# A change to a kernel

A Trainium2 kernel in raw Bass. Each change is traced through the code before it is run; then its result is given, and at the end why.

## The inputs

From the reference program:

~~~python
D_MODEL = 1024
BATCH = 1
SEQ = 256
DEPTH = 2
GRID_W = 64
CTX_LEN = 256
N_MIXERS = 3
N_MOD = 9
FFN_HIDDEN = 256 * ((8 * D_MODEL + 767) // 768)
FFN_RESIDUAL = 0.5
DN_HEAD_DIM = 128
DN_HEADS = D_MODEL // DN_HEAD_DIM
DN_CONV = 5
DN_CHUNK = 64
SWA_HEAD_DIM = 64
SWA_HEADS = D_MODEL // SWA_HEAD_DIM
SWA_KV_HEADS = SWA_HEADS // 4
WINDOW = 128
ATTN_BLOCK = 128
RET_HEADS = 4
RET_QK_DIM = D_MODEL // RET_HEADS
RET_V_DIM = 2 * RET_QK_DIM
RET_CHUNK = 128
ROPE_BASE = 10000.0
EPS = 1e-6
DEPTH_2 = 1
MEM_LEN = 256
NEG_INF = -1e30
CONV_DIM = D_MODEL
CONV_KERNEL = 31
SSD_INNER = 2 * D_MODEL
SSD_HEAD_DIM = 64
SSD_HEADS = SSD_INNER // SSD_HEAD_DIM
SSD_GROUPS = 4
SSD_STATE = 128
SSD_CONV = 4
SSD_CHUNK = 128
SSD_XBC = SSD_INNER + 2 * SSD_GROUPS * SSD_STATE
ATTN_HEADS = 16
ATTN_KV_HEADS = 4
ATTN_HEAD_DIM = 64
ATTN_DIM = ATTN_HEADS * ATTN_HEAD_DIM
ATTN_KV_DIM = ATTN_KV_HEADS * ATTN_HEAD_DIM
ATTN_WINDOW = 128
REL_BUCKETS = 32
REL_MAX_DIST = 128
XATTN_HEADS = 4
def setup_inputs(seed=0):
    out = dict(first_inputs(seed))
    for name, value in second_inputs(seed + 1).items():
        if name != "x":
            out[name + "_2"] = value
    return out
def setup_inputs(seed=0):
    import zlib
    import numpy as np
    out = dict(_drawn_inputs(seed))
    spreads = {}
    factors = {'norm_g': 5.744,
     'dn_o_gain': 8.0,
     'swa_q_gain': 8.0,
     'swa_k_gain': 8.0,
     'swa_sink': 8.0,
     'rel_table_2': 28.777,
     'norm_mix_2': 4.604,
     'gate_bias_2': 31.88,
     'conv_dw_b_2': 31.827,
     'conv_ln_g_2': 39.525,
     'conv_ln_b_2': 184.73,
     'ssd_conv_b_2': 32.759,
     'ssd_D_2': 200.0,
     'ssd_norm_g_2': 30.564,
     'attn_q_norm_2': 8.0,
     'attn_k_norm_2': 8.0,
     'attn_sinks_2': 200.0,
     'norm_xattn_2': 8.0,
     'norm_mem_2': 8.0,
     'xattn_q_norm_2': 8.0,
     'xattn_k_norm_2': 8.0,
     'norm_mlp_2': 14.176}
    for name, (base, spread) in spreads.items():
        noise = np.random.default_rng([zlib.crc32(name.encode()), seed]).standard_normal(out[name].shape)
        drawn = base * np.exp(spread * noise) if base else spread * noise
        out[name] = __import__('jax').numpy.asarray(drawn.astype(out[name].dtype))
    for name, factor in factors.items():
        out[name] = (out[name] * factor).astype(out[name].dtype)
    return out
~~~

## The kernel

This version passes the check below. Parts that the changes do not touch are left out, as marked.

~~~python
from contextlib import ExitStack
import concourse.bass as bass
from concourse import mybir
F32 = mybir.dt.float32
F32R = mybir.dt.float32r
ACT = mybir.ActivationFunctionType
ALU = mybir.AluOpType
AX_X = mybir.AxisListType.X
P = 128
D = 1024
KT = D // P
CTX, LAT = 256, 256
TOK = CTX + LAT
FFN = 2816
FT = FFN // P
EPS = 1e-6
BANK = 512
# ... lines 18 to 24 stand in the diff
DN_HEADS = D // P
ORDER = ((0, 1, 2, 3), (1, 0, 3, 2))
INNER, GROUPS = 16, 4
class Progress:
    def __init__(self, sem, steps, counted):
        self.sem, self.steps, self.counted, self.count = sem, steps, counted, 0
    def mark(self, *names):
        self.count += 1
        for name in names:
            assert self.steps.setdefault(name, self.count) == self.count, f"two steps are called {name}"
        return self.sem, 1
    def after(self, *name):
        if name not in self.steps:
            assert not self.counted, f"nothing makes {name}"
            return self.sem, 1
        return self.sem, self.steps[name]
# ... lines 41 to 71 left out
class Kit:
    def __init__(self, nc, ctx, dram, steps, counted):
        self.nc, self.dram, self.counted = nc, dram, counted
        sem = lambda name: ctx.enter_context(nc.semaphore(name))
        self.PE, self.AC, self.DV, self.PO = (
# ... lines 77 to 83 stand in the diff
        f = lambda name, *shape, dtype=F32: ctx.enter_context(nc.sbuf_tensor(name, [P, *shape], dtype))
# ... lines 85 to 91 stand in the diff
            at = 0
            for n, shape in PACKS[name]:
# ... lines 94 to 97 left out
        self.cond32 = f("cond32", KT, 32)
        self.mod, self.scale, self.gate = f("mod", 288), f("scale", 2, 3, 16), f("gate", 2, 3, 16)
# ... lines 100 to 108 left out
    def places(self):
        at = self.at
        r = lambda name, kb, *shape: at(name, int(kb * KB), *shape, dtype=F32R)
        f = lambda name, kb, *shape: at(name, int(kb * KB), *shape)
        self.n_hi, self.n_lo = r("normed_hi", 0, KT, TOK), r("normed_lo", 16, KT, TOK)
        self.work = f("norm_work", 32, KT, TOK)
# ... lines 115 to 121 stand in the diff
        self.dg = {n: f("dn_" + n, 133 + .25 * m, 64) for m, n in enumerate(("g", "beta", "gc", "eg_neg", "ekd", "ea"))}
        self.o_hi, self.o_lo = r("dn_o_hi", 32, KT, TOK), r("dn_o_lo", 48, KT, TOK)
# ... lines 124 to 134 left out
        self.vnew, self.vnd, self.S = ([f(f"dn_{n}{d}", 120 + m + .5 * d, P) for d in range(2)] for m, n in enumerate(("vnew", "vnd", "state")))
# ... lines 136 to 156 left out
        self.cme, self.st = f("ssd_cme", 10, 3, 2, P), f("ssd_st", 15, 2, P)
# ... lines 158 to 168 left out
def feed_act(k, act, limit):
    F = k.F
    while F.hi_made < limit:
# ... lines 172 to 175 left out
        k.nc.scalar.activation(k.WH[:, u % SLOTS, :], k.W[:, u % LANDS, :], ACT.Copy).then_inc(*k.AC.mark(("unit hi", u)))
        F.hi_made += 1
def feed_pool(k, pool, limit):
    F = k.F
    while F.lo_made < limit:
        u = F.lo_made
        pool.wait_ge(*k.AC.after("unit hi", u))
# ... lines 183 to 190 left out
def tile_parts(k, pe, stream, tile, width=P):
    per = 1024 // width
    u, at = k.F.base[stream] + tile // per, tile % per * width
# ... lines 194 to 196 left out
def linear(k, pe, st, stream, n_tiles, depth, x, tokens, freed, ready=None, first=1, beside=None, banks=4):
# ... lines 198 to 201 left out
        mm = three(nc, k.B[n % banks][:, 0:tokens], w, x(d), d == 0, d == depth - 1)
# ... lines 203 to 214 left out
    for d in range(depth):
        if ready is not None and ready(d) is not None:
            pe.wait_ge(*ready(d))
        for n in range(first):
            one(n, d)
    for n in range(first):
        if beside is not None:
            beside(n)
    for n in range(first, n_tiles):
        begin(n)
        for d in range(depth):
# ... lines 226 to 246 stand in the diff
    nc = k.nc
    if u % 4 < 3:
# ... lines 249 to 255 stand in the diff
def ada_act(k, act, u):
    act.wait_ge(*k.PE.after("ada acc", u))
    if u % 4 < 3:
        return
    if u >= 4:
        act.wait_ge(*k.PE.after("ada turned", u - 4))
    k.nc.scalar.activation(k.pieces[:], k.B[6][:, 0:256], ACT.Copy).then_inc(*k.AC.mark(("ada piece", u)))
def ada_dve(k, dve, u):
    nc = k.nc
    if u % 4 < 3:
        return
    dve.wait_ge(*k.PE.after("ada turned", u))
# ... lines 268 to 297 stand in the diff
        act.wait_ge(*ready)
    if d >= 2:
        act.wait_ge(*k.PE.after(st, "stat", d - 2))
    k.nc.scalar.activation(k.sq[:, d % 2, 0:tokens], src, ACT.Square).then_inc(*k.AC.mark((st, "sq", d)))
def stat_pe(k, pe, st, d, tokens, bank=4):
    pe.wait_ge(*k.AC.after(st, "sq", d))
    for c in range(tokens // P):
        mm = k.nc.tensor.matmul(ck(k.B[bank], c), k.sq[:, d % 2, c * P:(c + 1) * P], k.C["ones"],
                                start=d == 0 and c == 0, stop=d == KT - 1, skip_group_check=True)
    mm.then_inc(*k.PE.mark((st, "stat", d)))
def busy_pe(k, n, bank=6):
    for _ in range(n):
        k.nc.tensor.matmul(k.B[bank][:, 0:256], k.C["ident"], k.C["cond_pack"][:, 0:256], start=True, stop=True)
# ... lines 311 to 316 left out
        if not last and st not in QUIET:
            busy_pe(k, 1)
    mm.then_inc(*k.PE.mark((st, "stat", KT - 1)))
def sums_act(k, act, st, d, src, ready):
    tokens = src.shape[-1]
    act.wait_ge(*ready)
# ... lines 323 to 326 left out
def sums_dve(k, dve, st, d, tokens):
# ... lines 328 to 331 left out
    k.nc.vector.tensor_tensor(s, s, k.sq[:, d % 2, 0:tokens], ALU.add).then_inc(*k.DV.mark((st, "sum", d)))
def rms_act(k, act, st, tokens, bank=4):
# ... lines 334 to 336 left out
    k.nc.scalar.activation(k.rms[:, 0:n], sums, ACT.Sqrt, scale=1.0 / D, bias=k.C["eps"]).then_inc(*k.AC.mark((st, "rms")))
QUIET = ("norm00", "norm xattn")
def spread_pe(k, pe, st, tokens, bank=5):
    if st not in QUIET:
# ... lines 341 to 343 left out
        mm = k.nc.tensor.transpose(k.B[bank][:, c * P:(c + 1) * P], k.rr[:, c:c + 1].to_broadcast([P, P]), k.C["ident"])
    mm.then_inc(*k.PE.mark((st, "spread")))
    if st not in QUIET:
        busy_pe(k, BUSY[tokens])
BUSY = {TOK: 7, LAT: 4}
def norm_act(k, act, st, work, hi, parts, when=None):
    if when is not None:
        act.wait_ge(*when)
    for d in range(KT):
        act.wait_ge(*k.DV.after(st, "x", d))
        for n, (a, b, scale, shift) in enumerate(parts):
            k.nc.scalar.activation(hi(d)[:, a:b], work(d)[:, a:b], ACT.Identity, scale=scale(d),
                                   bias=shift(d) if shift else 0.0).then_inc(*k.AC.mark(*([(st, "hi", d)] if n == len(parts) - 1 else [])))
# ... lines 357 to 360 left out
def norm_x_dve(k, dve, st, d, src, work, tokens, bank=5):
# ... lines 362 to 364 left out
def norm_z_dve(k, dve, st, d, work, parts):
    dve.wait_ge(*k.AC.after(st, "hi", d))
    for n, (a, b, scale, shift) in enumerate(parts):
        k.nc.vector.tensor_scalar(work(d)[:, a:b], work(d)[:, a:b], scale(d), shift(d) if shift else None, ALU.mult,
                                  *((ALU.add,) if shift else ())).then_inc(*k.DV.mark(*([(st, "z", d)] if n == len(parts) - 1 else [])))
def norm_dve(k, dve, st, src, work, tokens, parts, bank=5):
# ... lines 371 to 376 left out
def norm_pool(k, pool, st, work, hi, lo):
    for d in range(KT):
        pool.wait_ge(*k.DV.after(st, "z", d))
        k.nc.gpsimd.tensor_tensor(lo(d), work(d), hi(d).bitcast(F32), ALU.subtract).then_inc(*k.PO.mark((st, "lo", d)))
def modulated(k, l, n, first=0):
    col = lambda c: lambda d: k.scale[:, l, n, 2 * d + c:2 * d + c + 1]
    shift = lambda c: lambda d: k.mod[:, ((l * 9 + n * 3) * KT + d) * 2 + c:((l * 9 + n * 3) * KT + d) * 2 + c + 1]
    return [(a - first, b - first, col(c), shift(c)) for c, (a, b) in enumerate(((0, CTX), (CTX, TOK))) if b > first]
def gated(k, l, n):
# ... lines 386 to 398 stand in the diff
        feed_act(k, act, k.F.ahead(stream, max(n + 1, 2) * KT))
        if n % 2 == 0:
            act.wait_ge(*k.PE.after(st, "acc", n))
            if p >= 2:
                act.wait_ge(*k.DV.after(st, "lo", p - 2))
            nc.scalar.activation(k.sil[:, p % 2, 0:tokens], k.B[n % 4][:, 0:tokens], ACT.Silu).then_inc(*k.AC.mark((st, "silu", p)))
# ... lines 405 to 414 stand in the diff
        dve.wait_ge(*k.PE.after(st, "acc", 2 * p + 1))
        dve.wait_ge(*k.AC.after(st, "silu", p))
# ... lines 417 to 426 stand in the diff
    def freed(n):
        if n >= 4:
            return k.DV.after(st, "ev", n - 4)
        return k.DV.after(up, "raw", FT - 2 + n // 2) if n % 2 else k.AC.after(up, "silu", FT - 2 + n // 2)
    return freed
def down_ready(k, up):
    return lambda d: k.DV.after(up, "lo", max(d, FT - 3)) if d in (0, FT - 2, FT - 1) else None
def out_pe(k, pe, st, stream, depth, x, tokens, freed, ready, stat=None, first=1, beside=None, late=False):
    def after(n):
        if beside is not None:
            beside(n)
    linear(k, pe, st, stream, KT, depth, x, tokens, freed, ready, first=first, beside=after)
    if stat and not late:
        sums_pe(k, pe, stat, tokens)
def out_act(k, act, st, stream, depth, tokens, stat=None, first=1):
# ... lines 442 to 445 left out
def out_dve(k, dve, st, tokens, gate=None, stat=None):
    nc = k.nc
    first = TOK - tokens
    for n in range(KT):
# ... lines 450 to 452 left out
        if gate is None:
            x = k.X[:, n, first:TOK]
            nc.vector.tensor_tensor(x, x, k.B[n % 4][:, 0:tokens], ALU.add).then_inc(*k.DV.mark((st, "ev", n)))
        else:
            for c, (a, b) in enumerate(((0, CTX), (CTX, TOK))):
                if b > first:
                    x = k.X[:, n, a:b]
                    nc.vector.scalar_tensor_tensor(x, k.B[n % 4][:, a - first:b - first], gate(n, c), x, ALU.mult,
# ... lines 461 to 467 stand in the diff
def column(t, n):
    return t[:, n:n + 1]
def by_head(t, h):
    return lambda a: t[:, a * 8 + h:a * 8 + h + 1]
def delta_pe(k, pe):
    nc, st = k.nc, "dn"
# ... lines 474 to 478 left out
    def beside(n):
        m = n - 3
        if 0 <= m < 16:
            pe.wait_ge(*k.AC.after(st, "sq", m))
            for c in range(CHUNKS):
# ... lines 484 to 490 stand in the diff
                mm = nc.tensor.transpose(k.B[5][:, c * 32:(c + 1) * 32], k.abt[0:32, c * P:(c + 1) * P], k.C["ident"][0:32, 0:32])
# ... lines 492 to 508 left out
                    mm = nc.tensor.transpose(ck(k.B[bank], c), column(k.rr, m * 4 + c).to_broadcast([P, P]), k.C["ident"])
# ... lines 510 to 512 left out
def delta_act(k, act):
    nc, st = k.nc, "dn"
    B, dg, tmp = k.B, k.dg, k.ab_tmp
    ab = B[5][:, 0:128].rearrange("p (x w h) -> p x w h", w=2, h=8)
    for n in range(DN_TILES):
# ... lines 518 to 545 left out
                nc.scalar.activation(k.rms[:, 0:64], B[4][:, 0:64], ACT.Sqrt, bias=k.C["eps"]).then_inc(*k.AC.mark((st, "rms")))
        else:
# ... lines 548 to 554 stand in the diff
    x = bank[:, 0:tokens].rearrange("p (s t) -> p s t", s=seqs)
    y = y.rearrange("p (s t) -> p s t", s=seqs)
    if before is not None:
        dve.wait_ge(*before)
# ... lines 559 to 561 left out
    for j in others:
# ... lines 563 to 566 left out
        nc.vector.scalar_tensor_tensor(y[:, :, a:b], x[:, :, a + shift:b + shift], taps[:, j:j + 1], y[:, :, a:b], ALU.mult,
                                       ALU.add).then_inc(*k.DV.mark(last))
def delta_dve(k, dve):
    nc, st = k.nc, "dn"
    B, dg, tmp, C = k.B, k.dg, k.ab_tmp, k.C
    ab = B[5][:, 0:128].rearrange("p (x w h) -> p x w h", w=2, h=8)
    eights = lambda t: t.rearrange("p (x h) -> p x h", h=8)
    for n in range(1, DN_TILES):
# ... lines 575 to 579 left out
        if m == 1:
            dve.wait_ge(*k.PE.after(st, "ab"))
            nc.vector.tensor_tensor(eights(tmp[:, 0]), ab[:, :, 0, :], eights(C["dn_dt_bias"]), ALU.add).then_inc(*k.DV.mark((st, "x")))
            dve.wait_ge(*k.DV.after(st, "x"))
            nc.vector.scalar_tensor_tensor(tmp[:, 1], tmp[:, 0], -1.0, tmp[:, 0], ALU.mult, ALU.max).then_inc(*k.DV.mark((st, "|x|")))
        if m == 2:
            dve.wait_ge(*k.AC.after(st, "ln"))
            nc.vector.scalar_tensor_tensor(tmp[:, 3], tmp[:, 0], 0.0, tmp[:, 2], ALU.max, ALU.add).then_inc(*k.DV.mark((st, "softplus")))
# ... lines 588 to 592 left out
            dve.wait_ge(*k.DV.after(st, "gc"))
            nc.vector.tensor_tensor(dg["ekd"][:], B[5][:, 192:256], dg["gc"][:], ALU.subtract).then_inc(*k.DV.mark((st, "to end")))
# ... lines 595 to 601 stand in the diff
        if m >= QKV:
            for j in (m - QKV, m - QKV + 8):
# ... lines 604 to 608 left out
        mm = k.nc.tensor.matmul(ck(bank, c), lhs[:, c, :], rhs[:, c, :], start=True, stop=True)
# ... lines 610 to 619 left out
        for rows, to in which:
# ... lines 621 to 625 left out
        mm = k.nc.tensor.matmul(bank[to, c * 64:c * 64 + 64], lhs(c), rhs(c), start=True, stop=True)
# ... lines 627 to 629 left out
        mm = k.nc.tensor.transpose(ck(bank, c), src(c), k.C["ident"])
# ... lines 631 to 647 left out
    for bank, rhs, name, d in ((k.B[6], kh, "kk", 0), (k.B[7], qh, "kq", 1)):
# ... lines 649 to 693 left out
        mm = nc.tensor.matmul(ck(k.B[2 + d], c), k.Y[d][:, c, :], k.vtok[i % 2][:, c, :], start=c == 0, stop=True,
                              skip_group_check=True)
# ... lines 696 to 726 left out
        mm = k.nc.tensor.matmul(k.B[5][:, 256 + 64 * c:320 + 64 * c], ck(k.osq, c), k.C["ones"][:, 0:64], start=True, stop=True)
# ... lines 728 to 737 left out
        levels, after = i < DN_HEADS, i + 1 < DN_HEADS
# ... lines 739 to 768 left out
def heads_pool(k, pool):
    nc = k.nc
    ident = k.level[:, 2 * SMALL, :].unsqueeze(1).to_broadcast([P, CHUNKS, BLK])
    def masks(i, d):
# ... lines 773 to 786 left out
        nc.gpsimd.tensor_tensor(y[:], ident, y[:], ALU.subtract).then_inc(*k.PO.mark(("head", i, "y0", d)))
# ... lines 788 to 812 left out
def heads_act(k, act):
    nc, B, dg = k.nc, k.B, k.dg
# ... lines 815 to 850 left out
        at = slice(4 * (i + 1 - n), 4 * (i + 1))
# ... lines 852 to 858 left out
        levels, after = i < DN_HEADS, i + 1 < DN_HEADS
# ... lines 860 to 905 left out
    for i in range(DN_HEADS):
        act.wait_ge(*k.DV.after("head", i, "out"))
        nc.scalar.activation(k.o_hi[:, i, :], k.z[:, i, :], ACT.Copy).then_inc(*k.AC.mark(("head", i, "o hi")))
def heads_dve(k, dve):
    nc, B, dg, C = k.nc, k.B, k.dg, k.C
    w4 = lambda t: flat(t[:])
    per_chunk = lambda t, c, d, i: column(t, (c * 2 + d) * 8 + i)
    def differences(i, d):
# ... lines 914 to 916 left out
        for c in range(CHUNKS):
            nc.vector.scalar_tensor_tensor(k.qkt[i % 3][d][:, c, :], ck(B[6 + d], c), column(dg["gc"], (d * 4 + c) * 8 + i),
                                           C["behind"][:, d, :], ALU.subtract, ALU.add).then_inc(*k.DV.mark(("head", i, "dd", d, c)))
# ... lines 920 to 976 left out
        levels, after = i < DN_HEADS, i + 1 < DN_HEADS
# ... lines 978 to 1032 left out
        at = slice(16 * half, 16 * half + 16)
# ... lines 1034 to 1048 left out
        self.st, self.q, self.keys, self.v, (self.o_hi, self.o_lo) = st, q, keys, v, o
        self.sc, self.pt, self.cols = sc, pt, cols
        self.n_tokens, self.first, self.blocks = n_tokens, first, blocks
# ... lines 1052 to 1058 left out
        mm = k.nc.tensor.matmul(k.B[bank][:, at + 2 * c:at + 2 * c + 2], k.sq[:, n % 2, c * P:(c + 1) * P], sel,
                                start=True, stop=True)
# ... lines 1061 to 1066 left out
            mm = k.nc.tensor.matmul(half(k.B[bank], hh)[:, to + c * P:to + (c + 1) * P], r, k.C["ident"], start=True, stop=True)
    mm.then_inc(*k.PE.mark((st, name + " spread", n)))
def window_project_pe(k, pe, w, ready, before):
    nc, st, x = k.nc, w.st, w.x
# ... lines 1071 to 1078 left out
    linear(k, pe, st + " k", w.streams[0], 2, KT, lambda d: [t[:, d, 0:w.n_tokens] for t in x], w.n_tokens,
           before, ready, first=2)
# ... lines 1081 to 1134 left out
    nc, st = k.nc, w.st
    kt, qt = w.n_tokens // P, LAT // P
    def square(name, n, tile):
        tokens = tile.shape[-1]
# ... lines 1139 to 1172 left out
    nc, st, C = k.nc, w.st, k.C
# ... lines 1174 to 1212 left out
    nc, st = k.nc, w.st
# ... lines 1214 to 1220 left out
            mm = nc.tensor.transpose(k.B[4 + x % 2][:, blk(t)], w.sc[:, n % 2, x, blk(t)], k.C["ident"])
# ... lines 1222 to 1225 left out
        at = (2 * (n // 4) + hh) * HEAD
# ... lines 1227 to 1249 left out
    nc, st = k.nc, w.st
# ... lines 1251 to 1273 left out
    nc, st = k.nc, w.st
# ... lines 1275 to 1327 left out
    for at in range(KT):
# ... lines 1329 to 1398 left out
    nc.vector.tensor_tensor(k.merged[:, n, :], k.merged[:, n, :], gate, ALU.add).then_inc(*k.DV.mark((st, "add", n)))
def beside_pe(k, pe, j):
    n = j % KT
    stream, st, hi, lo = ("w_attn_out", "attn out", k.o2_hi, k.o2_lo) if j < KT else ("w_conv_out", "conv out", k.cv_hi, k.cv_lo)
# ... lines 1403 to 1411 left out
        mm = three(k.nc, k.B[2][:, 0:LAT], tile_parts(k, pe, stream, t), (hi[:, d, :], lo[:, d, :]), d == 0, d == KT - 1)
    mm.then_inc(*k.PE.mark(("unit used", k.F.unit(stream, t)), (st, "acc", n)))
def beside_dve(k, dve, j):
    bank = k.B[2][:, 0:LAT]
# ... lines 1416 to 1436 left out
                mm = nc.tensor.transpose(k.B[4][:, 64 + t * 32:64 + (t + 1) * 32], k.dtt[0:32, t * P:(t + 1) * P], k.C["ident"][0:32, 0:32])
# ... lines 1438 to 1447 left out
                mm = nc.tensor.transpose(k.B[5][:, blk(c)], k.rr[:, 8 + c:9 + c].to_broadcast([P, P]), k.C["ident"])
# ... lines 1449 to 1459 left out
                mm = nc.tensor.transpose(k.B[6][:, blk(c)], k.rr[:, 10 + c:11 + c].to_broadcast([P, P]), k.C["ident"])
            mm.then_inc(*k.PE.mark(("ln", "spread")))
    for d in range(KT):
        mm = three(nc, k.B[5][:, 256:256 + LAT], tile_parts(k, pe, "w_dt", d), both2(k)(d), d == 0, d == KT - 1)
# ... lines 1464 to 1548 left out
        mm = nc.tensor.transpose(k.B[4][:, g * P:(g + 1) * P], state_in(g)[:, 0:P], k.C["ident"])
# ... lines 1550 to 1568 left out
            mm = nc.tensor.transpose(k.B[3 + j % 2][:, blk(c)], k.xbc[:, j, blk(c)], k.C["ident"])
# ... lines 1570 to 1670 left out
def ssd_heads_dve(k, dve):
    nc, sg, C = k.nc, k.sg, k.C
    def first(j):
# ... lines 1674 to 1685 left out
        for x, (hh, c) in enumerate(SSD_COMBOS):
            col = c * 32 + 2 * j + hh
            nc.vector.scalar_tensor_tensor(k.dec2[:, j % 3, x, :], ck(k.B[j % 2], x), sg["cs"][:, col:col + 1], C["behind"][:, 0, :],
                                           ALU.subtract, ALU.add).then_inc(*k.DV.mark(("ssd", "dd", j, x)))
# ... lines 1690 to 1697 left out
    def outputs(j):
        dve.wait_ge(*k.PE.after("ssd", "y", j))
        nc.vector.scalar_tensor_tensor(k.xbc[:, j, :], k.xbc[:, j, :], C["ssd_d"][:, j:j + 1], k.B[6 + j % 2][:, 0:LAT], ALU.mult,
                                       ALU.add).then_inc(*k.DV.mark(("ssd", "y1", j)))
# ... lines 1702 to 1718 left out
    nc.vector.tensor_tensor(pairs, pairs, quads[:, :, 0:2, :], ALU.add).then_inc(*k.DV.mark(("ssd", "pairs")))
    nc.vector.tensor_tensor(t[:, 48:56], t[:, 48:56], s[:, 288:296], ALU.add).then_inc(*k.DV.mark(("mem", "eights")))
    dve.wait_ge(*k.DV.after("mem", "eights"))
    nc.vector.tensor_tensor(t[:, 24:32].rearrange("p (g c) -> p g c", c=2), pairs[:, :, 0, :], pairs[:, :, 1, :],
                            ALU.add).then_inc(*k.DV.mark(("ssd", "sums")))
    nc.vector.tensor_tensor(t[:, 56:60], t[:, 48:52], t[:, 52:56], ALU.add).then_inc(*k.DV.mark(("mem", "fours")))
    dve.wait_ge(*k.DV.after("mem", "fours"))
    nc.vector.tensor_tensor(t[:, 60:62], t[:, 56:58], t[:, 58:60], ALU.add).then_inc(*k.DV.mark(("mem", "sums")))
# ... lines 1727 to 1737 left out
            mm = nc.tensor.transpose(k.B[4 + g][:, blk(c)], k.rr[:, 2 * g + c:2 * g + c + 1].to_broadcast([P, P]), k.C["ident"])
        if g == 0:
            for c in range(2):
                mm = nc.tensor.transpose(k.B[4][:, blk(2 + c)], k.rr[:, 8 + c:9 + c].to_broadcast([P, P]), k.C["ident"])
# ... lines 1742 to 1744 left out
def ssd_out_act(k, act):
    nc = k.nc
    for t in range(INNER):
        act.wait_ge(*k.DV.after("ssd", "scaled", t))
        nc.scalar.activation(k.y_hi[:, t, :], k.xbc[:, t, :], ACT.Copy).then_inc(*k.AC.mark(("ssd", "y hi", t)))
        if t > 8 and t % 2:
            feed_act(k, act, k.F.ahead("w_ssd_out", 4 * (t - 6)))
    for n in range(4, KT + 4):
        feed_act(k, act, k.F.ahead("w_ssd_out", min(n, KT - 1) * INNER))
        for d in range(2 * n - 8, min(2 * n - 6, KT)):
            act.wait_ge(*k.DV.after("mem", "z", d))
            nc.scalar.activation(k.mem_hi[:, d, :], k.mem[:, d, :], ACT.Copy).then_inc(*k.AC.mark(("mem", "hi", d)))
        if n >= KT + 2:
            feed_act(k, act, k.F.ahead("w_ssd_out", INNER * KT - UNIT * (KT + 3 - n)))
        act.wait_ge(*k.DV.after("ssd out", "add", n - 4))
        nc.scalar.activation(k.m_hi[:, n - 4, :], k.merged[:, n - 4, :], ACT.Copy).then_inc(*k.AC.mark(("merged", "hi", n - 4)))
def ssd_out_dve(k, dve):
    nc, C = k.nc, k.C
    dve.wait_ge(*k.AC.after("ssd", "rms"))
    nc.vector.reciprocal(k.rr[:, 0:10], k.rms[:, 0:10]).then_inc(*k.DV.mark(("ssd", "r")))
    def low(t):
        dve.wait_ge(*k.AC.after("ssd", "y hi", t))
# ... lines 1767 to 1780 left out
def ssd_out_pool(k, pool):
    feed_pool(k, pool, k.F.ahead("w_ssd_out", 4 * (INNER - 7)))
    for n in range(4, KT):
        feed_pool(k, pool, k.F.ahead("w_ssd_out", n * INNER))
        for d in (2 * n - 8, 2 * n - 7):
            pool.wait_ge(*k.AC.after("mem", "hi", d))
            k.nc.gpsimd.tensor_tensor(k.mem_lo[:, d, :], k.mem[:, d, :], k.mem_hi[:, d, :].bitcast(F32), ALU.subtract).then_inc(*k.PO.mark(("mem", "lo", d)))
    feed_pool(k, pool, k.F.ahead("w_xk", UNIT))
    for n in range(KT):
        pool.wait_ge(*k.AC.after("merged", "hi", n))
        k.nc.gpsimd.tensor_tensor(k.m_lo[:, n, :], k.merged[:, n, :], k.m_hi[:, n, :].bitcast(F32), ALU.subtract).then_inc(*k.PO.mark(("merged", "lo", n)))
def ln_pool(k, pool):
    for d in range(KT):
        pool.wait_ge(*k.AC.after("ln", "hi", d))
# ... lines 1795 to 1805 left out
def cross_vq_pe(k, pe):
    nc = k.nc
    mem = lambda d: (k.mem_hi[:, d, :], k.mem_lo[:, d, :])
    for e in range(2):
        for d in range(KT):
# ... lines 1811 to 1816 left out
            for c in range(2):
                if d == 0:
                    pe.wait_ge(*k.DV.after("mix", "ev", 4 + 2 * e + c))
# ... lines 1820 to 1834 left out
    at = (0 if st == "cross k" else 8) + n // 2 * 2
# ... lines 1836 to 1839 left out
        mm = k.nc.tensor.matmul(k.B[7][:, at + c:at + c + 1], k.xsq[:, n % 2, blk(c)], k.C["ones"][:, 0:1],
                                start=n == 0 and c == 0, stop=n % 2 == 1, skip_group_check=True)
    mm.then_inc(*k.PE.mark((st, "stat", n)))
def cross_spread_pe(k, pe, st):
    at = 0 if st == "cross k" else 8
# ... lines 1845 to 1860 left out
    at = 0 if st == "cross k" else 8
# ... lines 1862 to 1886 left out
    at = 0 if st == "cross k" else 8
# ... lines 1888 to 1911 left out
            mm = nc.tensor.transpose(k.B[4 + x % 2][:, blk(t)], k.xsc[:, x % 4, blk(t)], k.C["ident"])
# ... lines 1913 to 1932 left out
def cross_heads_act(k, act):
    nc = k.nc
    mx, nm, sums, rt = (k.xcols[:, n, :] for n in range(4))
    for x in range(10):
# ... lines 1937 to 1948 left out
        if x >= 2:
# ... lines 1950 to 1952 left out
            nc.scalar.activation(k.xo_hi[:, 2 * h:2 * h + 2, blk(b)], k.B[6 + y % 2][:, 0:256].rearrange("p (e t) -> p e t", e=2),
                                 ACT.Copy).then_inc(*k.AC.mark(("cross", "o hi", y)))
def cross_heads_dve(k, dve):
# ... lines 1956 to 1962 left out
    def outs(y):
        h, b = CROSS[y]
        dve.wait_ge(*k.AC.after("cross", "o hi", y))
# ... lines 1966 to 1985 left out
def mlp2_act(k, act):
    nc = k.nc
    def high(n):
        act.wait_ge(*k.DV.after("up2", "square", n))
        nc.scalar.activation(k.mh_hi[:, n, :], k.square[:, n % 4, :], ACT.Copy).then_inc(*k.AC.mark(("up2", "hi", n)))
# ... lines 1991 to 2000 left out
def mlp2_dve(k, dve):
    nc = k.nc
    def low(n):
        dve.wait_ge(*k.AC.after("up2", "hi", n))
        nc.vector.tensor_tensor(k.mh_lo[:, n, :], k.square[:, n % 4, :], k.mh_hi[:, n, :].bitcast(F32), ALU.subtract).then_inc(*k.DV.mark(("up2", "lo", n)))
    for n in range(4 * KT):
        dve.wait_ge(*k.AC.after("up2", "relu", n))
        if n >= 4:
            dve.wait_ge(*k.AC.after("up2", "hi", n - 4))
        nc.vector.tensor_tensor(k.square[:, n % 4, :], k.relu[:, n % 4, :], k.B[n % 8][:, 0:LAT], ALU.mult).then_inc(*k.DV.mark(("up2", "square", n)))
        if n:
# ... lines 2012 to 2021 stand in the diff
def second_norm(k):
    return (lambda d: k.X[:, d, CTX:TOK], lambda d: k.work2[:, d, :], lambda d: k.m_hi[:, d, :], lambda d: k.m_lo[:, d, :])
def hidden(k, tokens):
# ... lines 2025 to 2047 stand in the diff
    out_pool(k, pool, "w_" + down, FT)
def start_pe(k, pe):
    pe.wait_ge(*k.AC.after("cond"))
    for u in range(ADA_FIRST):
        ada_pe(k, pe, u)
        if u:
            ada_turn_pe(k, pe, u - 1)
# ... lines 2055 to 2060 left out
def start_act(k, act):
    act.wait_ge(k.cond_landed, 16)
    act.wait_ge(*k.DV.after("cond zero"))
    k.nc.scalar.activation(k.cond32[:, :, 0:2], k.C["cond"], ACT.Silu).then_inc(*k.AC.mark(("cond",)))
# ... lines 2065 to 2073 left out
def start_dve(k, dve):
    src, work, hi, lo = first_norm(k, TOK)
    k.nc.vector.memset(k.cond32[:], 0.0).then_inc(*k.DV.mark(("cond zero",)))
# ... lines 2077 to 2128 left out
def norm_of_act(k, act, st, tokens, where, parts, when=None):
    src, work, hi, lo = where
# ... lines 2131 to 2169 left out
def norm_of_dve(k, dve, st, tokens, where, parts):
    src, work, hi, lo = where
# ... lines 2172 to 2212 left out
def pool_program(k, pool):
    norm = lambda st, where: norm_pool(k, pool, st, *where[1:])
# ... lines 2215 to 2247 left out
    norm("norm mlp", second)
    feed_pool(k, pool, len(k.F.source))
def sp_program(k, sp, out):
    F, dram = k.F, k.dram
    def load(u):
        if u >= LANDS:
# ... lines 2254 to 2263 stand in the diff
        sp.wait_ge(*k.DV.after("mlp10 down", "ev", KT - 1))
        for t, name in ((k.bucket[0:32, :], "late_bucket"), (k.rel[0:32, :], "late_rel_table"), (k.band[:], "late_band")):
            sp.dma_start(t, dram[name]).then_inc(k.rel_landed, 16)
    def mem():
        sp.wait_ge(*k.PE.after("attn out", "acc", KT - 1))
        sp.dma_start(k.mem[:], dram["late_mem"]).then_inc(k.mem_landed, 16)
# ... lines 2270 to 2273 left out
    sp.dma_start(k.C["cond_pack"][:], dram["cond_pack"]).then_inc(k.cond_landed, 16)
    for u in range(2):
        ada_dma(k, sp, u)
    sp.dma_start(k.X[:], dram["tokens"]).then_inc(k.tokens_landed, 16)
# ... lines 2278 to 2281 left out
    for u in range(LANDS, len(F.source)):
        if u == 3 * UNIT:
            sp.dma_start(k.C["pack"][:], dram["pack"]).then_inc(k.pack_landed, 16)
# ... lines 2285 to 2287 left out
    for n in range(KT):
        sp.wait_ge(*k.DV.after("down2", "ev", n))
        sp.dma_start(out[:, n, :], k.X[:, n, CTX:TOK]).then_inc(k.stored, 16)
    sp.wait_ge(k.stored, 16 * KT)
# ... lines 2292 to 2332 left out
def rows(a, *shape):
    import numpy as np
    return np.broadcast_to(a.reshape(shape), (P, *shape))
def shape_constants(c, t):
# ... lines 2337 to 2367 left out
    t["late_window"] = np.stack([np.concatenate([np.zeros((P, CTX), f), m], 1) for m in window], 1)
# ... lines 2369 to 2372 left out
    bucket = np.where(dist < 16, np.maximum(dist, 0), np.minimum(large, 31))
    t["late_bucket"] = (np.arange(32)[:, None] == bucket[None, :]).astype(f)
# ... lines 2375 to 2382 stand in the diff
            pack(t, f"w_down{l}{n}", I["ffn_w2"][l, n])
    dn = I["dn_w_in"][0]
    pack(t, "w_dn", np.concatenate([padded(dn[:, 4096:]), dn[:, :4096]], 1))
    pack(t, "w_dn_out", I["dn_w_out"][0])
    wq = I["swa_w_qkv"][0]
    order = np.concatenate([np.arange(h * HEAD, (h + 1) * HEAD) for h in Q_HEADS])
# ... lines 2389 to 2401 left out
def layout_second(I, c, t):
    import numpy as np
    I = {n[:-2]: (a if n in ("mem_2", "rel_table_2") else a[0]) for n, a in I.items() if n.endswith("_2")}
# ... lines 2405 to 2427 left out
def layout(I):
# ... lines 2429 to 2433 left out
    for name, members in PACKS.items():
        t[name] = np.concatenate([np.asarray(c[n], np.float32).reshape(P, size_of(shape)) for n, shape in members], 1)
    return {n: np.ascontiguousarray(a, dtype=np.float32) for n, a in t.items()}
def kernel(**inputs):
    import numpy as np
    import concourse.bacc as bacc
    from concourse.bass_utils import run_bass_kernel_spmd
# ... lines 2441 to 2447 stand in the diff
    got = run_bass_kernel_spmd(nc, [arrays], core_ids=[0]).results[0]["out"]
    return got.transpose(2, 1, 0).reshape(1, LAT, D)
~~~

## The check

Each version is built for the chip and then run in the instruction-level simulator with its race detector on. The run must end, and the outputs must be finite and agree with the reference within bounds. A version can fail by a data race, a semaphore race, a deadlock, NaN or inf, wrong values, a read of memory that it has not written, or a refusal by the build. The simulator fills memory that was never written with NaN and refuses most reads of bytes that still belong to an earlier tile. The race detector takes semaphore waits and drains, with what follows from them, as order. Queue order serves between TensorE's matmuls and transposes, except in the row-tile case below; on another engine it does not order a compute instruction's write after an earlier compute instruction's read, whatever the distance. It also counts as data races, when nothing orders them, two engines on one PSUM bank and 32-partition quadrant, reads included; two matmuls from different row tiles of one tiling mode into one bank and quadrant; and two Pool instructions in which different Q7 cores both read or both write the same 16 partitions, the cores being counted from each operand's start partition. A wait on an engine's compute instruction covers its earlier compute instructions. Most reads of SBUF or PSUM bytes last written under another tensor's name are refused, padding included.

## Change 1, to the kernel above

~~~diff
--- before.py
+++ after.py
@@ -18,7 +18,7 @@
 UNIT = 8
 LANDS, SLOTS = 3, 4
 KB = 1024
-ADA_FIRST = 8
+ADA_FIRST, ROW_LANDS = 8, 4
 CHUNKS = TOK // P
 BLK, SMALL = 32, 5
 LAST = 6
@@ -77,7 +77,8 @@
             Progress(sem(name), steps.setdefault(name, {}), counted)
             for name in ("pe_done", "act_done", "dve_done", "pool_done"))
         self.landed = [sem(f"weights_landed_{n}") for n in range(LANDS)]
-        self.ada_landed = [sem(f"ada_landed_{n}") for n in range(ADA_FIRST + 1)]
+        self.ada_landed = [sem(f"ada_landed_{n}") for n in range(ADA_FIRST)]
+        self.row_landed = [sem(f"ada_rows_landed_{n}") for n in range(ROW_LANDS)]
         self.tokens_landed, self.cond_landed, self.pack_landed = sem("tokens_landed"), sem("cond_landed"), sem("pack_landed")
         self.level_landed, self.rope_landed, self.rel_landed = sem("level_landed"), sem("rope_landed"), sem("rel_landed")
         self.mem_landed, self.skewed, self.stored = sem("mem_landed"), sem("skewed"), sem("stored")
@@ -85,7 +86,9 @@
         self.X = f("residual", KT, TOK)
         self.W = f("weights_landing", LANDS, 1024)
         self.WH, self.WL = (f(n, SLOTS, 1024, dtype=F32R) for n in ("weights_hi", "weights_lo"))
-        self.B = [ctx.enter_context(nc.psum_tensor(f"bank{b}", [P, BANK], F32)) for b in range(8)]
+        self.B = [ctx.enter_context(nc.psum_tensor(f"bank{b}", [P, BANK], F32)) for b in range(4)]
+        self.upper = ctx.enter_context(nc.psum_tensor("upper_banks", [P, 4 * BANK], F32))
+        self.B += [self.upper[:, b * BANK:(b + 1) * BANK] for b in range(4)]
         self.C = {}
         for name in PACKS:
             t = f("k_" + name, dram[name].shape[1])
@@ -115,7 +118,9 @@
         self.hid_hi, self.hid_lo = r("hidden_hi", 32, FT, TOK), r("hidden_lo", 76, FT, TOK)
         self.sqs = f("square_sums", 133, TOK)
         self.sil, self.sq = f("silus", 120, 2, TOK), f("squares", 120, 2, TOK)
-        self.ada = [f(f"ada_first{u}", 32 + 8 * u, 2048) for u in range(ADA_FIRST)] + [f("ada_landing", 124, 2048)]
+        self.ada = [f(f"ada_first{u}", 32 + 8 * u, 2048) for u in range(ADA_FIRST)]
+        self.row = [f(f"ada_rows{n}", at, D) for n, at in enumerate((128, 135.5, 139.5, 143.5))]
+        self.row_out = f("ada_products", 124, D)
         self.pieces = f("ada_pieces", 132, 256)
         self.qkv, self.z, self.convs = f("dn_qkv", 32, 24, TOK), f("dn_z", 80, KT, TOK), f("dn_convs", 96, 4, TOK)
         self.abt, self.ab_tmp = f("dn_abt", 104, TOK), f("dn_ab_tmp", 106, 4, 64)
@@ -226,21 +231,17 @@
             one(n, d)
         if beside is not None:
             beside(n)
-def ada_slot(u):
-    return (u, 0) if u < ADA_FIRST else (ADA_FIRST, u - ADA_FIRST)
 def ada_dma(k, eng, u):
-    slot, before = ada_slot(u)
-    eng.dma_start(k.ada[slot][:], k.dram["w_ada"][u]).then_inc(k.ada_landed[slot], 16)
+    eng.dma_start(k.ada[u][:], k.dram["w_ada"][u]).then_inc(k.ada_landed[u], 16)
 def ada_pe(k, pe, u):
     nc = k.nc
-    slot, before = ada_slot(u)
-    pe.wait_ge(k.ada_landed[slot], 16 * (before + 1))
+    pe.wait_ge(k.ada_landed[u], 16)
     if u >= 4 and u % 4 == 0:
         pe.wait_ge(*k.AC.after("ada piece", u - 1))
     for d in range(2):
         for j in range(4):
             mm = nc.tensor.matmul(k.B[6][32 * j:32 * j + 32, 0:256], k.cond32[:, u % 4 * 2 + d, :],
-                                  k.ada[slot][:, (d * 4 + j) * 256:(d * 4 + j + 1) * 256],
+                                  k.ada[u][:, (d * 4 + j) * 256:(d * 4 + j + 1) * 256],
                                   start=u % 4 == 0 and d == 0, stop=u % 4 == 3 and d == 1, skip_group_check=True)
     mm.then_inc(*k.PE.mark(("ada acc", u)))
 def ada_turn_pe(k, pe, u):
@@ -249,7 +250,7 @@
         return
     pe.wait_ge(*k.AC.after("ada piece", u))
     if u >= 4:
-        pe.wait_ge(*k.DV.after("ada mod", u - 4))
+        pe.wait_ge(*k.DV.after("ada mod", u // 4 - 1))
     for m in range(2):
         mm = nc.tensor.matmul(k.B[7][:, 8 * m:8 * m + 8], k.pieces[:, m * P:(m + 1) * P], k.C["sel"], start=True, stop=True)
     mm.then_inc(*k.PE.mark(("ada turned", u)))
@@ -268,30 +269,53 @@
     at = slice(4 * u - 12, 4 * u + 4)
     by_tile = lambda t: t.rearrange("p (j m c) -> p m j c", j=4, m=2)
     nc.vector.tensor_tensor(by_tile(k.mod[:, at]), k.B[7][:, 0:16].rearrange("p (m j c) -> p m j c", m=2, j=4),
-                            by_tile(k.C["ada_b"][:, at]), ALU.add).then_inc(*k.DV.mark(("ada mod", u)))
-    l, n, j = u // 36, u % 36 // 12, u % 12 // 4
+                            by_tile(k.C["ada_b"][:, at]), ALU.add).then_inc(*k.DV.mark(("ada mod", u // 4)))
+    ada_whole_dve(k, dve, u // 4)
+def ada_whole_dve(k, dve, v):
+    nc = k.nc
+    l, n, j = v // 9, v % 9 // 3, v % 3
     if j:
-        dve.wait_ge(*k.DV.after("ada mod", u))
-        m = k.mod[:, (u - 3) * 4:(u + 1) * 4]
+        dve.wait_ge(*k.DV.after("ada mod", v))
+        m = k.mod[:, 16 * v:16 * v + 16]
         if j == 1:
             g = k.C["norm_g"][:, (l * 3 + n) * 16:(l * 3 + n + 1) * 16]
             nc.vector.scalar_tensor_tensor(k.scale[:, l, n, :], m, 1.0, g, ALU.add, ALU.mult).then_inc(*k.DV.mark(("ada scale", l, n)))
         else:
             nc.vector.tensor_scalar(k.gate[:, l, n, :], m, 1.0 if n == 1 else 0.5, None, ALU.mult).then_inc(*k.DV.mark(("ada gate", l, n)))
-def ada_beside_pe(k, pe, n, units):
-    if n >= 2 and (n - 2) // 2 < len(units):
-        (ada_turn_pe if n % 2 else ada_pe)(k, pe, units[(n - 2) // 2])
-def ada_beside_act(k, act, n, units):
-    if n == 0 and units:
-        ada_dma(k, act, units[0])
-    if n >= 2 and n % 2 == 0 and (n - 2) // 2 < len(units):
-        u = units[(n - 2) // 2]
-        ada_act(k, act, u)
-        if u != units[-1]:
-            ada_dma(k, act, u + 1)
-def ada_beside_dve(k, dve, n, units):
-    if n >= 2 and n % 2 == 1 and (n - 2) // 2 < len(units):
-        ada_dve(k, dve, units[(n - 2) // 2])
+ROWS_FIRST = 2 * KT
+ROWS = {"mlp00": (16, 64), "mlp01": (64, 104), "mlp10": (104, 144)}
+def rows_until(st, p):
+    a, b = ROWS[st]
+    return a + (b - a) * (p + 1) // FT
+def rows_pe(k, pe, st):
+    for c in range(2):
+        for d in range(KT):
+            mm = k.nc.tensor.transpose(k.upper[:, c * D + d * P:c * D + (d + 1) * P],
+                                       k.cond32[:, d, c:c + 1].to_broadcast([P, P]), k.C["ident"])
+    mm.then_inc(*k.PE.mark((st, "cond rows")))
+def rows_dma(k, act, st, p):
+    a, b = ROWS[st]
+    first = a if p == 0 else min(rows_until(st, p - 2) + ROW_LANDS - 1 if p >= 2 else a + ROW_LANDS - 1, b)
+    for r in range(first, min(rows_until(st, p - 1) + ROW_LANDS - 1 if p else a + ROW_LANDS - 1, b)):
+        if r - ROWS_FIRST >= ROW_LANDS:
+            act.wait_ge(*k.DV.after("ada row", r - ROW_LANDS))
+        act.dma_start(k.row[r % ROW_LANDS][:], k.dram["w_ada_rows"][r - ROWS_FIRST]).then_inc(k.row_landed[r % ROW_LANDS], 16)
+def rows_dve(k, dve, st, p):
+    nc = k.nc
+    a, b = ROWS[st]
+    if p == 0:
+        dve.wait_ge(*k.PE.after(st, "cond rows"))
+    for r in range(rows_until(st, p - 1) if p else a, rows_until(st, p)):
+        dve.wait_ge(k.row_landed[r % ROW_LANDS], 16 * ((r - ROWS_FIRST) // ROW_LANDS + 1))
+        if r > a:
+            dve.wait_ge(*k.DV.after("ada row", r - 1))
+        for c in range(2):
+            nc.vector.tensor_tensor_reduce(k.row[r % ROW_LANDS][:] if c else k.row_out[:], k.row[r % ROW_LANDS][:], k.upper[:, c * D:(c + 1) * D], 1.0,
+                                           k.C["ada_b"][:, 2 * r + c:2 * r + c + 1], ALU.mult, ALU.add,
+                                           k.mod[:, 2 * r + c:2 * r + c + 1]).then_inc(
+                *k.DV.mark(*([("ada row", r)] if c else []), *([("ada mod", r // KT)] if c and r % KT == KT - 1 else [])))
+        if r % KT == KT - 1:
+            ada_whole_dve(k, dve, r // KT)
 def square_act(k, act, st, d, src, ready):
     tokens = src.shape[-1]
     if ready is not None:
@@ -386,13 +410,12 @@
     return lambda d, c: k.gate[:, l, n, 2 * d + c:2 * d + c + 1]
 def up_freed(k, st):
     return lambda n: None if n < 4 else (k.DV.after(st, "raw", (n - 4) // 2) if n % 2 else k.AC.after(st, "silu", (n - 4) // 2))
-def up_pe(k, pe, st, stream, x, tokens, ready, units=(), extra=None):
+def up_pe(k, pe, st, stream, x, tokens, ready):
     def beside(n):
-        ada_beside_pe(k, pe, n, units)
-        if extra is not None:
-            extra(n)
+        if n == 0 and st in ROWS:
+            rows_pe(k, pe, st)
     linear(k, pe, st, stream, 2 * FT, KT, x, tokens, up_freed(k, st), ready, first=2, beside=beside)
-def up_act(k, act, st, stream, tokens, hi, units=(), extra=None):
+def up_act(k, act, st, stream, tokens, hi):
     nc = k.nc
     for n in range(2 * FT):
         p = n // 2
@@ -405,10 +428,9 @@
         else:
             act.wait_ge(*k.DV.after(st, "raw", p))
             nc.scalar.activation(hi(p), k.sil[:, p % 2, 0:tokens], ACT.Copy).then_inc(*k.AC.mark((st, "hi", p)))
-        ada_beside_act(k, act, n, units)
-        if extra is not None:
-            extra(n)
-def up_dve(k, dve, st, tokens, hi, lo, units=(), extra=None):
+        if n % 2 and st in ROWS:
+            rows_dma(k, act, st, p)
+def up_dve(k, dve, st, tokens, hi, lo):
     nc = k.nc
     for p in range(FT):
         s = k.sil[:, p % 2, 0:tokens]
@@ -417,10 +439,8 @@
         nc.vector.tensor_tensor(s, s, k.B[(2 * p + 1) % 4][:, 0:tokens], ALU.mult).then_inc(*k.DV.mark((st, "raw", p)))
         dve.wait_ge(*k.AC.after(st, "hi", p))
         nc.vector.tensor_tensor(lo(p), s, hi(p).bitcast(F32), ALU.subtract).then_inc(*k.DV.mark((st, "lo", p)))
-        for n in (2 * p, 2 * p + 1):
-            ada_beside_dve(k, dve, n, units)
-        if extra is not None:
-            extra(p)
+        if st in ROWS:
+            rows_dve(k, dve, st, p)
 def up_pool(k, pool, stream):
     feed_pool(k, pool, k.F.ahead(stream, 2 * FT * KT))
 def down_freed(k, up, st):
@@ -461,7 +481,6 @@
                                                    ALU.add).then_inc(*k.DV.mark(*([(st, "ev", n)] if c else [])))
 def out_pool(k, pool, stream, depth):
     feed_pool(k, pool, k.F.ahead(stream, KT * depth) - 1)
-ADA_FIRST_UP, ADA_DELTA, ADA_SECOND_UP, ADA_THIRD_UP = range(8, 28), range(28, 36), range(36, 56), range(56, 72)
 QKV, DN_TILES = 24, 33
 flat = lambda t: t.rearrange("p a b -> p (a b)")
 ck = lambda t, c: t[:, c * P:(c + 1) * P]
@@ -484,7 +503,6 @@
                 mm = nc.tensor.matmul(k.B[4][:, m * 4 + c:m * 4 + c + 1], k.sq[:, m % 2, c * P:(c + 1) * P], k.C["ones"][:, 0:1],
                                       start=m == 0 and c == 0, stop=True, skip_group_check=True)
             mm.then_inc(*k.PE.mark((st, "stat", m)))
-        ada_beside_pe(k, pe, n, ADA_DELTA)
         if n == 2:
             pe.wait_ge(*k.AC.after(st, "abt"))
             for c in range(CHUNKS):
@@ -548,7 +566,6 @@
             m = n - 1 - QKV
             act.wait_ge(*k.PE.after(st, "acc", n))
             nc.scalar.activation(k.z[:, m, :], B[n % 4][:], ACT.Silu).then_inc(*k.AC.mark((st, "z", m)))
-        ada_beside_act(k, act, n, ADA_DELTA)
 def short_conv(k, dve, st, name, n, bank, y, seqs, length, taps, mid, before):
     nc = k.nc
     tokens, width = seqs * length, taps.shape[1]
@@ -595,7 +612,6 @@
         if m == 6:
             dve.wait_ge(*k.AC.after(st, "ekd"))
             nc.vector.tensor_scalar(dg["eg_neg"][:], dg["eg_neg"][:], -1.0, None, ALU.mult).then_inc(*k.DV.mark((st, "-eg")))
-        ada_beside_dve(k, dve, n, ADA_DELTA)
         if m == QKV - 1:
             dve.wait_ge(*k.AC.after(st, "rms"))
             nc.vector.reciprocal(k.rr[:, 0:64], k.rms[:, 0:64]).then_inc(*k.DV.mark((st, "r")))
@@ -2012,10 +2028,10 @@
             low(n - 1)
     low(4 * KT - 1)
     out_dve(k, dve, "down2", LAT)
-MLPS = {"mlp00": ("norm00", "up00", "down00", 0, 0, TOK, "norm01", ADA_FIRST_UP),
-        "mlp01": ("norm02", "up01", "down01", 0, 2, TOK, "norm10", ADA_SECOND_UP),
-        "mlp10": ("norm10", "up10", "down10", 1, 0, TOK, "norm11", ADA_THIRD_UP),
-        "mlp11": ("norm12", "up11", "down11", 1, 2, LAT, "norm mix", ())}
+MLPS = {"mlp00": ("norm00", "up00", "down00", 0, 0, TOK, "norm01"),
+        "mlp01": ("norm02", "up01", "down01", 0, 2, TOK, "norm10"),
+        "mlp10": ("norm10", "up10", "down10", 1, 0, TOK, "norm11"),
+        "mlp11": ("norm12", "up11", "down11", 1, 2, LAT, "norm mix")}
 def first_norm(k, tokens):
     a = TOK - tokens
     return (lambda d: k.X[:, d, a:TOK], lambda d: k.work[:, d, 0:tokens], lambda d: k.n_hi[:, d, a:TOK], lambda d: k.n_lo[:, d, a:TOK])
@@ -2025,23 +2041,23 @@
     if tokens == TOK:
         return (lambda p: k.hid_hi[:, p, :], lambda p: k.hid_lo[:, p, :])
     return (lambda p: k.hid1_hi[:, p, :], lambda p: k.hid1_lo[:, p, :])
-def mlp_pe(k, pe, st, extra=None):
-    norm, up, down, l, n, tokens, after, units = MLPS[st]
+def mlp_pe(k, pe, st):
+    norm, up, down, l, n, tokens, after = MLPS[st]
     a = TOK - tokens
     hi, lo = hidden(k, tokens)
-    up_pe(k, pe, st, "w_" + up, lambda d: (k.n_hi[:, d, a:TOK], k.n_lo[:, d, a:TOK]), tokens, lambda d: k.PO.after(norm, "lo", d), units, extra)
+    up_pe(k, pe, st, "w_" + up, lambda d: (k.n_hi[:, d, a:TOK], k.n_lo[:, d, a:TOK]), tokens, lambda d: k.PO.after(norm, "lo", d))
     out_pe(k, pe, st + " down", "w_" + down, FT, lambda d: (hi(d), lo(d)), tokens, down_freed(k, st, st + " down"), down_ready(k, st), stat=after)
-def mlp_act(k, act, st, extra=None):
-    norm, up, down, l, n, tokens, after, units = MLPS[st]
-    up_act(k, act, st, "w_" + up, tokens, hidden(k, tokens)[0], units, extra)
+def mlp_act(k, act, st):
+    norm, up, down, l, n, tokens, after = MLPS[st]
+    up_act(k, act, st, "w_" + up, tokens, hidden(k, tokens)[0])
     out_act(k, act, st + " down", "w_" + down, FT, tokens, stat=after)
 def mlp_dve(k, dve, st):
-    norm, up, down, l, n, tokens, after, units = MLPS[st]
+    norm, up, down, l, n, tokens, after = MLPS[st]
     hi, lo = hidden(k, tokens)
-    up_dve(k, dve, st, tokens, hi, lo, units)
+    up_dve(k, dve, st, tokens, hi, lo)
     out_dve(k, dve, st + " down", tokens, gated(k, l, n), after)
 def mlp_pool(k, pool, st, between=None):
-    norm, up, down, l, n, tokens, after, units = MLPS[st]
+    norm, up, down, l, n, tokens, after = MLPS[st]
     up_pool(k, pool, "w_" + up)
     if between is not None:
         between()
@@ -2254,10 +2270,10 @@
             sp.wait_ge(*k.PO.after("unit lo", u - LANDS))
         sp.dma_start(k.W[:, u % LANDS, :], F.source[u]).then_inc(k.landed[u % LANDS], 16)
     def level():
-        sp.wait_ge(*k.DV.after("ada mod", ADA_DELTA[-1]))
+        sp.wait_ge(*k.DV.after("ada mod", ROWS["mlp00"][1] // KT - 1))
         sp.dma_start(k.level[:], dram["late_level"]).then_inc(k.level_landed, 16)
     def rope():
-        sp.wait_ge(*k.DV.after("ada mod", ADA_THIRD_UP[-1]))
+        sp.wait_ge(*k.DV.after("ada mod", ROWS["mlp10"][1] // KT - 1))
         sp.dma_start(k.rope[:], dram["late_rope"]).then_inc(k.rope_landed, 16)
         sp.dma_start(k.window[:], dram["late_window"]).then_inc(k.rope_landed, 16)
     def rel():
@@ -2375,8 +2391,8 @@
 def layout_first(I, c, t):
     import numpy as np
     two = lambda a: np.stack([a, a], -1)
-    t["w_ada"] = np.concatenate([I["ada_w"][l].reshape(4, 2, P, 9, 4, 256).transpose(3, 0, 2, 1, 4, 5).reshape(36, P, 2048)
-                                 for l in range(2)])
+    t["w_ada"] = I["ada_w"][0].reshape(4, 2, P, 9, 4, 256).transpose(3, 0, 2, 1, 4, 5).reshape(36, P, 2048)[:ADA_FIRST]
+    t["w_ada_rows"] = I["ada_w"].transpose(0, 2, 1).reshape(144, P, D)[ROWS_FIRST:]
     for l in range(2):
         for n in range(2):
             pack(t, f"w_up{l}{n}", I["ffn_w1"][l, n].reshape(D, 2, FT, P).transpose(0, 2, 1, 3).reshape(D, 2 * FFN))
@@ -2441,7 +2457,7 @@
     arrays = layout({n: np.asarray(a) for n, a in inputs.items()})
     steps = {}
     for counted in (False, True):
-        nc = bacc.Bacc("TRN2", target_bir_lowering=False, num_devices=1)
+        nc = bacc.Bacc("TRN2", target_bir_lowering=False, num_devices=1, dynamic_dma_scratch_size=1024)
         dram = {n: nc.dram_tensor(n, list(a.shape), F32, kind="ExternalInput").ap() for n, a in arrays.items()}
         out = nc.dram_tensor("out", [P, KT, LAT], F32, kind="ExternalOutput").ap()
         build(nc, dram, out, steps, counted)
~~~

### Trace

1. The diff, hunk by hunk.
 - `ROW_LANDS = 4` is added.
 - `ada_landed` shrinks from 9 semaphores to 8, and four `row_landed` are added.
 - Banks 4 to 7 become slices of one PSUM tensor, `upper`.
 - The landing buffer at 124 goes. `row` is placed at 128, 135.5, 139.5 and 143.5 KiB, and `row_out` at 124.
 - `ada_dma` and `ada_pe` index by `u` directly.
 - "ada mod" is named by `u // 4`.
 - `ada_whole_dve`, `rows_pe`, `rows_dma` and `rows_dve` are new. They touch `upper`, `row`, `row_out`, `mod`, `scale` and `gate`.
 - The up stage calls the row helpers in place of the unit helpers, and the delta stage loses its ada work.
 - `MLPS` loses a column.
 - `level` and `rope` wait on new names.
 - `w_ada` is cut to 8 units and `w_ada_rows` is added.
 - The DMA scratch becomes 1024.

2. PSUM shape. `upper` is `[P, 4 * BANK]` fp32, 8 KiB per partition, so with four 2 KiB banks the total is 16 KiB. Slice `b` starts at column 512·b. In `rows_pe` the output starts at `c * D + d * P`. For c=0, d=3 it covers 384:512; for c=1, d=7 it covers 1920:2048. No transpose straddles a bank.

3. Mathematics. A transpose of `k.cond32[:, d, c:c+1].to_broadcast([P, P])` puts cond value d·128+j in column j of every partition. `w_ada_rows` for row r holds output column r·128+p on partition p, against all 1024 inputs. The product summed from `ada_b[2r+c]` lands in `mod[2r+c]`, which matches the index in `modulated`, `((l*9+n*3)*KT+d)*2+c`. The eight old units fill `mod` columns 0:16 at u=3 and 16:32 at u=7, which are rows 0 to 15. Rows 16 to 143 follow, 128 in all, equal to 144-16. Closed.

4. Names. Old units mark "ada mod" 0 and 1, and rows mark r//8 = 2 to 17. For v=4, j=1 gives scale (0,1); for v=17, j=2 gives gate (1,2). `level` waits for 64//8-1 = 7 and `rope` for 17, and both are marked. At u=7 the turn waits for "ada mod" 0, the right predecessor. Closed.

5. Can row loads and consumers block each other? In mlp00, `rows_until` gives 18, 20, 22 for p=0, 1, 2.
 - Activation p=0 issues rows 16 to 18, and Vector p=0 consumes 16 and 17.
 - Activation p=1 issues 19 and 20. Row 20 waits for "ada row" 16, done in Vector p=0. Vector p=1 consumes 18 and 19.
 - At p=11, until(10)=40 and until(9)=37. DMAs run 40 to 42, and row 42 waits for row 38, in Vector p=10.
 - At p=21, until(20)=61 and the issue limit is min(64, 64), so row 63 is issued before it is consumed.
 - In mlp01 and mlp10 the last limit is min(a+38+3, b) = b.

 The Vector work of p-1 needs nothing from Activation p. No cycle appears.

6. Row semaphores. Row r uses `row_landed[r % 4]` and waits for 16·((r-16)//4+1): row 16 for 16, row 20 for 32, row 143 for 512. Row r is issued only after "ada row" r-4, and that step itself waited for the previous landing. One DMA is in flight per semaphore, so the Trainium skill's DMA page warning on two DMAs sharing one does not apply.

7. Are the upper banks free at `rows_pe`? It runs after the first tile's d loop, which waited for the norm's "lo" on every d. Behind those are the reads of the spread in bank 5 and the rms read of bank 4. For mlp00, the bank 6 piece copy and the bank 7 add precede the scale that the norm uses. Later, bank 4 gets sums that need down-stage evictions on Vector, issued after the last row. Vector waits for `(st, "cond rows")` at p=0. Closed on the printed lines. The waits inside the left-out `sums_pe` are not visible.

8. SBUF places. `row_out` is 124 to 128, row 0 is 128 to 132, pieces 132 to 133, `square_sums` 133 to 135, and rows 1 to 3 are 135.5 to 147.5. `hidden_lo` ends at 76+44=120 and the silus end at 124. These do not overlap. The arena size and allocator lines are left out, so the total cannot be formed.

9. The new Vector instruction takes `k.row` from SBUF and `k.upper[:, c*D:(c+1)*D]` from PSUM: one PSUM tensor input, as the Trainium skill's PSUM page allows. The bias is a `[P,1]` operand. All are fp32 and element aligned. The signature of `tensor_tensor_reduce` is not shown, so nothing is concluded from it.

10. Ordering within one row on Vector. Are the two c instructions ordered where they share bytes? The waits stand before the c loop: `dve.wait_ge(k.row_landed[...])` and `if r > a: dve.wait_ge(*k.DV.after("ada row", r - 1))`. Take r=16 in slot 0:
 - c=0 reads `row[0]` and `upper[:, 0:1024]`, and writes `row_out` and `mod[:, 32]`.
 - c=1 reads `row[0]` and `upper[:, 1024:2048]`, and writes `row[0]` and `mod[:, 33]`.

 The outputs differ, so no write-after-write arises. But c=1 writes all 4 KiB of `row[0]`, which c=0 reads, and no wait or drain stands between them. c=0's `then_inc` marks the step, yet nothing waits for that count before c=1. The next wait comes at r=17, after both.

11. Does queue order excuse that pair? The check states that on an engine other than TensorE, queue order does not order a write after an earlier read, whatever the distance. The Trainium skill's VectorE page describes the per-op DRAIN as a start-to-start gap and says it does not make a same-engine read-after-write safe; it does not say that the gap orders write-after-read. c=1 reading and writing `row[0]` in place is one instruction and is not the issue. The pair c=0 read, c=1 write is unordered by the stated rule, and it recurs for all 128 rows.

12. Other pairs. `row_out` is written by r and r+1 with the "ada row" wait between them. `row[0]` is rewritten by the DMA of row 20 after "ada row" 16. In `ada_whole_dve`, `mod` is read after `DV.after("ada mod", v)`, which covers all eight columns pairs. These close.

13. Weighing. The unordered overwrite of `k.row[r % ROW_LANDS]` by c=1 against c=0's read occurs in the first row of mlp00, on every schedule. Unseen space or the instruction's signature might refuse the build, but no printed line shows it. Simulated values would likely be right, and within c=1 each product reads its element before overwriting it. The forecast is a data race on the row landing buffer, reported at the first row.

Verdict before the run: it fails with a data race (chance of passing: 22 in 100).

### Result

The version passed the check. It also gave the right result on a Trainium2 chip.

## Why change 1 passed

A near version failed with a data race:

~~~text
RaceCondition: Single-core race (core 0)
WRITE(ada_products_69) without proper synchronization with prior op WRITE(ada_products_69) which is DVE instruction #32, but this WRITE is only synchronized with DVE instructions through #30.
[cut]
~~~

From that version to this one:

~~~diff
--- before.py
+++ after.py
@@ -308,6 +308,8 @@
     for r in range(rows_until(st, p - 1) if p else a, rows_until(st, p)):
         dve.wait_ge(k.row_landed[r % ROW_LANDS], 16 * ((r - ROWS_FIRST) // ROW_LANDS + 1))
+        if r > a:
+            dve.wait_ge(*k.DV.after("ada row", r - 1))
         for c in range(2):
-            nc.vector.tensor_tensor_reduce(k.row_out[:], k.row[r % ROW_LANDS][:], k.upper[:, c * D:(c + 1) * D], 1.0,
+            nc.vector.tensor_tensor_reduce(k.row[r % ROW_LANDS][:] if c else k.row_out[:], k.row[r % ROW_LANDS][:], k.upper[:, c * D:(c + 1) * D], 1.0,
                                            k.C["ada_b"][:, 2 * r + c:2 * r + c + 1], ALU.mult, ALU.add,
                                            k.mod[:, 2 * r + c:2 * r + c + 1]).then_inc(
~~~

Two instructions per row run back to back on Vector, and their product outputs could collide. `k.row[r % ROW_LANDS][:] if c else k.row_out[:]` separates them: c=0 writes `row_out`, while c=1 overwrites the row it reads. The next row's c=0 writes `row_out` again, and `dve.wait_ge(*k.DV.after("ada row", r - 1))` orders that.

The near version wrote `k.row_out[:]` for both c, with no "ada row" wait on Vector. Its message names a write to `ada_products_69` after a write by DVE instruction #32, with synchronization only through #30. Likely this is c=1 after c=0 of one row, since the first colliding pair is met there. The deciding rule comes from the message: two Vector writes to the same bytes need a synchronized order, which queue order does not give.

One pair remains: c=0 reads `k.row[...]`, then c=1 writes it, with no wait between. The check's text says queue order does not serve there, yet the run reported no race. No printed line explains that disagreement. On the chip, the Trainium skill's VectorE page shows the next operation held until the last input is consumed and the pipe drains, but also says that an operation "not held" starts earlier, so it proves no order here. The correct chip result shows no damage in that run.

The trace in hindsight. Step 13 forecast a race that the run did not report, and it rested on step 11's reading of the check. The pair in step 10 is real: c=0 reads `k.row[r % ROW_LANDS][:]` and c=1 writes it. Step 13 turned the check's general sentence, applied in step 11, into a report expected "on every schedule". It used only for the values, and not for the forecast of a race, that c=1 takes the same row as input, element for element, and it did not weigh that the VectorE page draws the next operation after the last input consumed. The conditional output beside the "ada row" wait showed that write-after-write was the hazard being separated. Those facts called for less certainty; they do not by themselves prove that the checker accepts the pair.

Step 12 was also too broad. `if r > a` skips the wait at rows 64 and 104, so "with the 'ada row' wait between them" is false there. Those rows are ordered by the cross-engine chain that ends in `dve.wait_ge(*k.PE.after(st, "cond rows"))`: the transposes follow the norm's "lo", which follows Vector's "z" steps, issued and counted after the earlier rows. The row counts and semaphore values of steps 5 and 6 recount correctly.

To carry over. When consecutive Vector instructions share a throwaway output, check write-after-write inside the pair, between iterations, and at the first iteration where a guarded wait is skipped. Judge a later in-place overwrite of a shared input as a separate and less certain case.
